# A change to a kernel

A Trainium2 kernel in Tile. Each change is traced through the code before it is run; then its result is given, and at the end why.

## The inputs

From the reference program:

~~~python
D_MODEL = 1024
BATCH = 1
SEQ = 1024
DEPTH = 2
NORM_EPS = 1e-6
GDN_HEADS = 4
GDN_HEAD_DIM = 128
GDN_WIDTH = GDN_HEADS * GDN_HEAD_DIM
GDN_CHUNK = 64
CONV_WIDTH = 4
GDN_COLS = 4 * GDN_WIDTH + 2 * GDN_HEADS
RWKV_HEADS = 8
RWKV_HEAD_DIM = 64
RWKV_WIDTH = RWKV_HEADS * RWKV_HEAD_DIM
DECAY_LORA = 64
AAA_LORA = 64
GATE_LORA = 128
RWKV_COLS = 3 * RWKV_WIDTH + DECAY_LORA + AAA_LORA + GATE_LORA
RWKV_GN_EPS = 64e-5
MIX_WIDTH = GDN_WIDTH + RWKV_WIDTH
LRU_WIDTH = D_MODEL
LRU_BLOCKS = 4
LRU_BLOCK = LRU_WIDTH // LRU_BLOCKS
LRU_C = 8.0
D_FF = -(-8 * D_MODEL // (3 * 256)) * 256
kernel_name = 'hybrid_gdn_rwkv7_rglru_block'
~~~

The reference program's inputs, by name, type and shape:

~~~text
x: float32 [1, 1024, 1024]
c: float32 [1, 1024]
norm_pre: float32 [2, 2, 1024]
norm_post: float32 [2, 2, 1024]
ada_w: float32 [2, 2, 1024, 3072]
ada_b: float32 [2, 2, 3072]
ffn_w_gate: float32 [2, 1024, 2816]
ffn_w_up: float32 [2, 1024, 2816]
ffn_w_down: float32 [2, 2816, 1024]
mix_w_in: float32 [1, 1024, 3848]
mix_w_out: float32 [1, 1024, 1024]
gdn_conv_w: float32 [1, 4, 1536]
gdn_a_log: float32 [1, 4]
gdn_dt_bias: float32 [1, 4]
gdn_norm_w: float32 [1, 128]
rwkv_mu: float32 [1, 1792]
rwkv_w0: float32 [1, 512]
rwkv_w2: float32 [1, 64, 512]
rwkv_a0: float32 [1, 512]
rwkv_a2: float32 [1, 64, 512]
rwkv_g2: float32 [1, 128, 512]
rwkv_k_k: float32 [1, 512]
rwkv_k_a: float32 [1, 512]
rwkv_r_k: float32 [1, 8, 64]
rwkv_ln_w: float32 [1, 512]
rwkv_ln_b: float32 [1, 512]
lru_w_in: float32 [1, 1024, 2048]
lru_conv_w: float32 [1, 4, 1024]
lru_conv_b: float32 [1, 1024]
lru_wa: float32 [1, 4, 256, 256]
lru_ba: float32 [1, 1024]
lru_wx: float32 [1, 4, 256, 256]
lru_bx: float32 [1, 1024]
lru_lambda: float32 [1, 1024]
lru_w_out: float32 [1, 1024, 1024]
~~~

## The kernel

This version passes the check below. Parts that the changes do not touch are left out, as marked.

~~~python
import math
from contextlib import ExitStack
from itertools import chain, cycle
import numpy as np
import concourse.bass as bass
import concourse.tile as tile
from concourse import mybir
from concourse._compat import with_exitstack
F32 = mybir.dt.float32
F32R = mybir.dt.float32r
F16 = mybir.dt.float16
BF16 = mybir.dt.bfloat16
AF = mybir.ActivationFunctionType
ALU = mybir.AluOpType
PSUM = bass.MemoryType.PSUM
DRAM = bass.MemoryType.DRAM
T, D, DFF = 1024, 1024, 2816
KD = D // 128
NF = DFF // 128
NORM_EPS = 1e-6
GN_EPS = 64e-5
EXPM05 = math.exp(-0.5)
PEK = (1, 3, 5, 7)
MIX0 = 12
FIRST_BG = 2
DEEP_F = 10
COUNTS = ((33, 24, 13), (25, 28, 25))
F_BANKS = ("mm", "mm", "es", "sb", "sa", "sa", "sa", "sb")
M_BANKS = ("mm", "mm", "es", "sa", "mm", "mm", "es", "sa")
G_TAGS = ("p",) * 6 + ("s1",) * 4 + ("cy",) * 6 + ("ar",) * 2 + ("s2",) * 2 + ("e",) * 2
RSCALE = 1024.0
NC32 = 832
G_LEVELS = 7
R_LEVELS = 6
NC16 = 128 + 64 + G_LEVELS * 128 + R_LEVELS * 64 + 512
def make_constants():
    p = np.arange(128)[:, None]
    f = np.arange(128)[None, :]
    f64 = np.arange(64)[None, :]
    q = p % 64
    ident = (p == f)
# ... lines 42 to 47 left out
    reset = np.broadcast_to(np.arange(512)[None, :] % 64 != 0, (128, 512))
    parts = [ident, ones, blk, incl, below, bk, i64]
    lev = [ident, i64]
    for n in range(G_LEVELS):
        s = 1 << n
        lev.append((p // (2 * s) == f // (2 * s)) & ((p // s) % 2 == 1) & ((f // s) % 2 == 0))
    for n in range(R_LEVELS):
        s = 1 << n
        lev.append((q // (2 * s) == f64 // (2 * s)) & ((f64 // s) % 2 == 1) & ((q // s) % 2 == 0))
    return np.concatenate([np.asarray(a, np.float32) for a in parts + lev + [reset]], 1)
class Block:
    def __init__(self, ctx, tc, a, out):
        self.ctx, self.tc, self.nc, self.a, self.out = ctx, tc, tc.nc, a, out
        self.n = 0
        self.run()
    def nm(self, s):
        self.n += 1
        return f"{s}_{self.n}"
    def pool(self, name, space=None):
        if space is None:
            return self.ctx.enter_context(self.tc.tile_pool(name=name, bufs=1))
        return self.ctx.enter_context(self.tc.tile_pool(name=name, bufs=1, space=space))
    def t(self, tag, shape, dt=F32, bufs=None):
        return self.pools[tag][0].tile(list(shape), dt, name=self.nm(tag), tag=tag, bufs=bufs or self.pools[tag][1])
    def tags(self, pool, **bufs):
        for k, b in bufs.items():
            self.pools[k] = (pool, b)
    def mm(self, out, lhsT, rhs, start=True, stop=True):
        self.nc.tensor.matmul(out, lhsT=lhsT, rhs=rhs, start=start, stop=stop)
    def tr(self, out, in_, n=128):
        self.nc.tensor.transpose(out, in_, self.ident[:n, :n])
    def act(self, out, in_, func, bias=0.0, scale=1.0, accum_out=None):
        if accum_out is not None:
            return self.nc.scalar.activation(out, in_, func, bias=bias, scale=scale, accum_out=accum_out)
        return self.nc.scalar.activation(out, in_, func, bias=bias, scale=scale)
    def split(self, full, tag, eng=None):
        hi, lo = self.pair(tag)
        self.nc.vector.tensor_copy(hi, full)
        (eng or self.nc.vector).tensor_tensor(lo, full, hi, ALU.subtract)
        return hi, lo
    def rsqrt(self, ps, scale, eps_col, tag="e"):
        n = ps.shape[-1]
        s = self.t(tag, [128, n])
        self.act(s, ps, AF.Identity, bias=eps_col, scale=scale)
        y = self.t(tag, [128, n])
        self.act(y, s, AF.Abs_reciprocal_sqrt)
        q = self.t(tag, [128, n])
        self.act(q, y, AF.Square)
        self.nc.vector.scalar_tensor_tensor(s, s, -0.5, q, ALU.mult, ALU.mult)
        self.nc.vector.scalar_tensor_tensor(q, s, 1.5, y, ALU.add, ALU.mult)
        return q
    def load_w(self, w, c0, nk=KD, n=128, tag=None):
        nc = self.nc
        step = 512 // n
        out = []
        for k0 in range(0, nk, step):
            m = min(step, nk - k0)
            wf = self.t(next(self.wtags), [128, step, n])[:, :m]
            nc.sync.dma_start(wf, w[k0 * 128:(k0 + m) * 128, c0:c0 + n].rearrange("(k p) c -> p k c", p=128))
            wh = self.t(tag or "wh", [128, step, n], F32R)[:, :m]
            wl = self.t(tag or "wl", [128, step, n], F32R)[:, :m]
            nc.scalar.copy(wh, wf)
            (nc.gpsimd if self.pool_lo and (self.pool_lo > 1 or k0) else nc.vector).tensor_tensor(wl, wf, wh, ALU.subtract)
            out += [(wh[:, k], wl[:, k]) for k in range(m)]
        return out
    def now(self, steps):
        while True:
            try:
                next(steps)
            except StopIteration as e:
                return e.value
    def together(self, tasks):
        done = [0] * len(tasks)
        left = list(range(len(tasks)))
        out = [None] * len(tasks)
        while left:
            j = min(left, key=lambda j: done[j] / tasks[j][1])
            try:
                next(tasks[j][0])
                done[j] += 1
            except StopIteration as e:
                out[j] = e.value
                left.remove(j)
        return out
    def gemm_fm(self, ps, w, xs):
        self.now(self.gemm_steps(ps, w, xs))
    def gemm_steps(self, ps, w, xs):
        nk = len(xs)
        for k in range(nk):
            (wh, wl), (xh, xl) = w[k], xs[k]
            self.mm(ps, wh, xh, start=(k == 0), stop=False)
            self.mm(ps, wh, xl, start=False, stop=False)
            self.mm(ps, wl, xh, start=False, stop=(k == nk - 1))
            yield
    def run(self):
        nc, a = self.nc, self.a
        self.pools = {}
        self.bg = iter(())
        self.abufs = iter(())
        self.wtags = cycle(("wf",))
        self.pool_lo = False
        self.c = self.pool("const")
        main = self.pool("main")
        self.tags(main, wf=2, wh=3, wl=3, ht=16, yx=9, sm1=6, ss=8, e=8, jk=1)
        psum = self.pool("psum", PSUM)
        self.tags(psum, mm=2, es=1, sa=3, sb=2)
        x1, x2, x3, mT = [self.dram(n) for n in ("x1", "x2", "x3", "mT")]
        with ExitStack() as self.ctx:
            self.tags(self.pool("start"), a0=6, k0=12, k1=1, wab=1)
            E = mybir.EngineType
            with self.tc.manual_schedule(engines={E.DVE, E.PE}):
                hs, AB, others = self.start()
            others()
            self.setup_constants()
            self.mixer_params(a["mix_w_in"][0])
        with ExitStack() as self.ctx:
            self.tags(self.pool("work"), p=12, ar=2, s1=8, cy=12, s2=4, st=2, gb=2, ad=4)
            rest = self.ctx
            with ExitStack() as self.ctx:
                self.tags(self.pool("mix"), lv=2, h16=5, ch=4, sg=2, gp=4, egc=3, **{f"S{i}": 1 for i in range(8)})
                hs, AB, late = self.mixer(a["x"][0], x1, mT, hs, AB)
            self.ctx = rest
            self.tags(self.pool("deep"), wd=6)
            self.layers(hs, AB, x1, x2, x3, late)
    def deepen(self):
        self.abufs = cycle((self.g2, self.w2a2, self.k16v))
        self.wtags = cycle(("wf",) * 2 + ("wd",) * 6)
    def pair(self, tag):
        if tag == "ar":
            u = self.t(tag, [128, 2, 512], F32R)
            return u[:, 0], u[:, 1]
        return self.t(tag, [128, 512], F32R), self.t(tag, [128, 512], F32R)
    def tick(self, n=1):
        for _ in range(n):
            next(self.bg, None)
    def drain(self):
        for _ in self.bg:
            pass
    def dram(self, name):
        return self.ctx.enter_context(self.tc.tile_pool(name="d" + name, bufs=1, space=DRAM)).tile([T, D], F32, name=name)
    def setup_constants(self):
        nc, a, c = self.nc, self.a, self.c
        k16 = c.tile([128, NC16], F16, name="k16")
        for j in range(0, NC16, 512):
            n = min(512, NC16 - j)
            st = self.t("k0", [128, 512])
            nc.sync.dma_start(st[:, :n], a["consts"][:, NC32 + j:NC32 + j + n])
            nc.vector.tensor_copy(k16[:, j:j + n], st[:, :n])
        self.id16 = k16[:, 0:128]
        self.k16v = k16[:, 0:1024].bitcast(F32)
        self.i64h = k16[:, 128:192]
        self.glev = [k16[:, 192 + 128 * n:320 + 128 * n] for n in range(G_LEVELS)]
        o = 192 + 128 * G_LEVELS
        self.reset = k16[:, NC16 - 512:]
        self.rlev = [k16[:, o + 64 * n:o + 64 * n + 64] for n in range(R_LEVELS)]
    def setup_columns(self):
        nc, a, c = self.nc, self.a, self.c
        rows = lambda ap, pat, **kw: ap.rearrange(pat, **kw)
        kt = self.t("k1", [128, 384])
        nc.sync.dma_start(kt, a["consts"][:, 128:512])
        k32 = c.tile([128, 448], F32, name="k32")
        nc.sync.dma_start(k32[:, 0:128], a["consts"][:, 0:128])
        nc.sync.dma_start(k32[:, 128:448], a["consts"][:, 512:NC32])
        kr = c.tile([128, 384], F32R, name="kr")
        nc.vector.tensor_copy(kr, kt)
# ... lines 213 to 215 left out
        ks = c.tile([128, 192], F32, name="ks")
        nc.gpsimd.tensor_scalar(ks[:, 0:128], self.ident, RSCALE, 0.0, ALU.mult, ALU.add)
        nc.gpsimd.tensor_scalar(ks[:, 128:192], self.i64, RSCALE, 0.0, ALU.mult, ALU.add)
        self.idents, self.i64s = ks[:, 0:128], ks[:, 128:192]
        dv = c.tile([128, 48], F32, name="dv")
        nc.vector.memset(dv[:, 40:48], -0.5)
        self.mhalf = dv[:, 40:48]
        cc = self.t("k0", [128, 128])
        nc.sync.dma_start(cc[0:8], a["c"].rearrange("o (k p) -> (o k) p", p=128))
        pcc = self.t("mm", [128, 512])
        self.tr(pcc[:, 0:8], cc[0:8], 8)
        sc = c.tile([128, 8], F32, name="sc")
        self.act(sc, pcc[:, 0:8], AF.Silu)
        self.sc = sc
        s1 = self.t("k0", [128, 128])
        nc.sync.dma_start(s1[0:32], rows(a["norm_pre"], "l s (k p) -> (l s k) p", p=128))
        nc.sync.dma_start(s1[32:128], rows(a["ada_b"], "l s (k p) -> (l s k) p", p=128))
        small = []
        s2 = self.t("k0", [128, 128])
        spec = [("rwkv_mu", "o (k p) -> (o k) p", 14), ("rwkv_w0", "o (k p) -> (o k) p", 4),
                ("rwkv_a0", "o (k p) -> (o k) p", 4), ("rwkv_k_k", "o (k p) -> (o k) p", 4),
# ... lines 237 to 241 left out
        for name, pat, n in spec:
            src = a[name].rearrange("o (k h) d -> (o k) (h d)", h=2) if pat is None else rows(a[name], pat, p=128)
            small.append((s2[r:r + n], src))
            off[name] = r
            r += n
        s3 = self.t("k0", [128, 128])
        r3 = 0
        off3 = {}
        for name in ("lru_conv_b", "lru_ba", "lru_bx", "lru_lambda"):
            small.append((s3[r3:r3 + 8], rows(a[name], "o (k p) -> (o k) p", p=128)))
            off3[name] = r3
            r3 += 8
        cols = c.tile([128, 288], F32, name="cols")
        pc = self.t("mm", [128, 512])
        self.pre = lambda l, s: cols[:, (2 * l + s) * 8:(2 * l + s) * 8 + 8]
        self.adab = lambda l, s: cols[:, 32 + (2 * l + s) * 24:32 + (2 * l + s) * 24 + 24]
        self.eps = {}
        for i, v in enumerate((4 * NORM_EPS, 512 * NORM_EPS ** 2, NORM_EPS, GN_EPS)):
            nc.vector.memset(dv[:, 32 + i:33 + i], v)
            self.eps[v] = dv[:, 32 + i:33 + i]
        def first():
            self.tr(pc[:, 0:128], s1)
            nc.vector.tensor_copy(cols[:, 0:128], pc[:, 0:128])
# ... lines 265 to 298 left out
    def softplus(self, x, n):
        nc = self.nc
        y = self.t("sm1", [128, n])
        self.act(y, x, AF.Abs)
        self.act(y, y, AF.Exp, scale=-1.0)
        l = self.softplus_rest(y, n)
        nc.vector.scalar_tensor_tensor(l, x, 0.0, l, ALU.max, ALU.add)
        return l
    def start(self):
        nc = self.nc
        first, others, small = self.setup_columns()
        ab = self.c.tile([128, 24], F32, name="ab00")
        A, B = ab[:, 16:24], ab[:, 0:8]
        xs, ss = [], []
        x = self.a["x"][0]
        def squares(t):
            xs.append(self.load_x(x, t))
            ss.append(self.t("sm1", [128, 2]))
            for j in range(2):
                self.square_sum(xs[t][j], ss[t][:, j:j + 1])
        def scaled(t):
            r = self.rstd(ss[t])
            for u in xs[t]:
                self.act(u, u, AF.Copy, scale=r)
# ... lines 323 to 327 left out
        accs, pts, sums, hs = {}, {}, {}, []
        def add(cb, k0):
            if k0 == 0:
                accs[cb] = self.t("k0", [128, 512]), self.t("k0", [128, 512]), self.t("sa", [128, 512])
# ... lines 332 to 344 left out
        def total(cb):
            acc, row, _ = accs.pop(cb)
            sums[cb] = self.ada_total(acc, row)
        def put(cb):
            self.ada_put(ab, sums.pop(cb), cb, 0, 0)
        def turn(k):
            pts[k] = self.turned_x(xs, k, ("mm", "sb"))
        def finish(ks):
            for k in ks:
                full = self.modulated(pts.pop(k), A, B, k)
                hs.append(self.split(full, "ht", nc.gpsimd if k % 2 else None))
# ... lines 356 to 379 left out
    def ada_add(self, acc, st, k):
        if k == 0:
            self.nc.vector.tensor_scalar(acc, st, self.sc[:, 0:1], 0.0, ALU.mult, ALU.add)
        else:
            self.nc.vector.scalar_tensor_tensor(acc, st, self.sc[:, k:k + 1], acc, ALU.mult, ALU.add)
    def ada_total(self, acc, row=None):
        ps = self.t("es", [128, 512])
        for m in range(4):
            sl = slice(m * 128, (m + 1) * 128)
            self.mm(ps[:, m:m + 1], acc[:, sl], self.ones[:, 0:1], stop=row is None)
            if row is not None:
                self.mm(ps[:, m:m + 1], row[0:1, sl], self.ones[0:1, 0:1], start=False)
        return ps
    def ada_put(self, ab, ps, cb, l, s):
        nc = self.nc
        nb = self.adab(l, s)
        nc.vector.tensor_tensor(ab[:, cb * 4:cb * 4 + 4], ps[:, 0:4], nb[:, cb * 4:cb * 4 + 4], ALU.add)
        if cb in (2, 3):
            o = 4 * cb - 8
            nc.vector.scalar_tensor_tensor(ab[:, 16 + o:20 + o], ab[:, 8 + o:12 + o], 1.0, self.pre(l, s)[:, o:o + 4], ALU.add, ALU.mult)
    def ada_steps(self, l, s, tag, blocks, res, gtag):
        nc, a = self.nc, self.a
        w = a["ada_w"][l, s]
        if 0 in blocks:
            ab = self.c.tile([128, 24], F32, name=f"ab{l}{s}")
        res["G"] = []
        for cb in blocks:
            acc = self.t(tag, [128, 512])
            for k in range(KD):
                st = next(self.abufs, None)
                if st is None:
                    st = self.t(tag, [128, 512])
                nc.sync.dma_start(st, w[k * 128:(k + 1) * 128, cb * 512:(cb + 1) * 512])
                self.ada_add(acc, st, k)
                yield
            if cb < 4:
                self.ada_put(ab, self.ada_total(acc), cb, l, s)
                if cb == 3:
                    res["A"], res["B"] = ab[:, 16:24], ab[:, 0:8]
            else:
                ps = self.t("es", [128, 512])
                o = (cb - 4) * 512
                br = self.t(tag, [128, 512])
                nc.sync.dma_start(br[0:1], a["ada_b"][l, s:s + 1, 2048 + o:2560 + o])
                nc.vector.tensor_tensor(acc[0:1], acc[0:1], br[0:1], ALU.add)
                self.mm(ps, self.ones, acc)
                wp = self.t(tag, [128, 512])
                nc.sync.dma_start(wp, a["norm_post"][l, s, o:o + 512].partition_broadcast(128))
                g = self.t(gtag, [128, 512])
                nc.vector.tensor_tensor(g, ps, wp, ALU.mult)
                res["G"].append(g)
            yield
    def load_x(self, x, t, tag="yx"):
        out = []
        for j in range(2):
            u = self.t(tag, [128, 512])
            self.nc.sync.dma_start(u, x[t * 128:(t + 1) * 128, j * 512:(j + 1) * 512])
            out.append(u)
        return out
    def rstd(self, ss):
        nc = self.nc
        r = self.t("sm1", [128, 1])
        nc.vector.tensor_tensor(r, ss[:, 0:1], ss[:, 1:2], ALU.add)
        nc.vector.tensor_scalar(r, r, 1.0 / D, NORM_EPS, ALU.mult, ALU.add)
        nc.gpsimd.tensor_tensor(r, r, self.mhalf[:, 0:1], ALU.pow)
        return r
    def square_sum(self, x, col):
        self.act(self.t("jk", [128, 512], BF16), x, AF.Square, accum_out=col)
    def normed(self, x, h):
        nc = self.nc
        xs = []
        for t in range(4):
            u = self.load_x(x, 4 * h + t)
            ss = self.t("sm1", [128, 2])
            for j in range(2):
                self.square_sum(u[j], ss[:, j:j + 1])
            r = self.rstd(ss)
            for j in range(2):
                nc.vector.tensor_scalar(u[j], u[j], r, 0.0, ALU.mult, ALU.add)
            xs.append(u)
        return xs
    def turned_x(self, xs, k, banks=("mm",)):
        ps = self.t(banks[k % len(banks)], [128, 512])
        for t in range(4):
            self.tr(ps[:, t * 128:(t + 1) * 128], xs[t][k // 4][:, (k % 4) * 128:(k % 4) * 128 + 128])
        return ps
    def modulated(self, ps, A, B, k):
        full = self.t("e", [128, 512])
        self.act(full, ps, AF.Identity, bias=B[:, k:k + 1], scale=A[:, k:k + 1])
        return full
    def to_h(self, xs, A, B):
        return [self.split(self.modulated(self.turned_x(xs, k), A, B, k), "ht") for k in range(KD)]
    def prenorm(self, x, h, A, B):
        return self.to_h(self.normed(x, h), A, B)
    def down(self, lhs, w, h, x_in, x_out, Gb, banks, xtag="yx", last=False, aside=None):
        nc = self.nc
        nk = w.shape[0] // 128
        ss = [self.t("ss", [128, 2]) for _ in range(4)]
        ys = [[None, None] for _ in range(4)]
        xs = None
        def prod(ps, g, w, t, k):
            (gh, gl), (wh, wl) = g, w
            sl = slice(t * 128, (t + 1) * 128)
            self.mm(ps, gh[:, sl], wh, start=(k == 0), stop=False)
            self.mm(ps, gh[:, sl], wl, start=False, stop=False)
            self.mm(ps, gl[:, sl], wh, start=False, stop=(k == nk - 1))
        def scaled(t, half):
            self.square_sum(ps[t], ss[t][:, half:half + 1])
            y = self.t("yx", [128, 512])
            nc.vector.tensor_tensor(y, ps[t], Gb[half], ALU.mult)
            ys[t][half] = y
        def finish(t):
            r = self.rstd(ss[t])
            xt = xs[t] if xs else self.load_x(x_in, 4 * h + t)
            for j in range(2):
                nc.vector.scalar_tensor_tensor(xt[j], ys[t][j], r, xt[j], ALU.mult, ALU.add)
                nc.sync.dma_start(x_out[(4 * h + t) * 128:(4 * h + t + 1) * 128, j * 512:(j + 1) * 512], xt[j])
        for half in range(2):
            ps = [self.t(banks[4 * half + t], [128, 512]) for t in range(4)]
            tail = []
            for k in range(nk):
                g = lhs(k)
                self.tick()
                if aside and half == 0 and k == nk // 2:
                    aside()
                in_tail = last and half == 1 and k >= nk - 7
                wp, = self.load_w(w[k * 128:(k + 1) * 128], half * 512, 1, 512, "ht" if in_tail else None)
                if in_tail:
                    tail.append((k, g, wp))
                else:
                    for t in range(4):
                        prod(ps[t], g, wp, t, k)
                if half == 1 and xtag != "yx" and k == min(nk - 1, 8):
                    xs = [self.load_x(x_in, 4 * h + t, xtag) for t in range(4)]
            for t in range(4):
                for k, g, wp in tail:
                    prod(ps[t], g, wp, t, k)
                scaled(t, half)
                if tail:
                    finish(t)
        if not last:
            for t in range(4):
                finish(t)
    def ffn(self, l, h, hs):
        nc, a = self.nc, self.a
        gs = []
        for f in range(NF):
            pg = self.t("mm", [128, 512])
            self.gemm_fm(pg, self.load_w(a["ffn_w_gate"][l], 128 * f), hs)
            pu = self.t("sa", [128, 512])
            self.gemm_fm(pu, self.load_w(a["ffn_w_up"][l], 128 * f), hs)
            g = self.t("e", [128, 512])
            self.act(g, pg, AF.Silu)
            nc.vector.tensor_tensor(g, pu, g, ALU.mult)
            gs.append(self.split(g, G_TAGS[f]))
            self.tick()
            if l == h == 0 and f == DEEP_F:
                self.deepen()
        return gs, a["ffn_w_down"][l]
    def lru(self, h, hs):
        nc, a = self.nc, self.a
        tt, stt, ts = nc.vector.tensor_tensor, nc.vector.scalar_tensor_tensor, nc.vector.tensor_scalar
        w = a["lru_w_in"][0]
        col = self.col
        E = lambda: self.t("e", [128, 512])
        if h == 0:
            n = self.t("sm1", [128, 8])
            ts(n, col["lru_lambda"], -1.0, 0.0, ALU.mult, ALU.add)
            sp = self.softplus(n, 8)
            self.cp = self.c.tile([128, 32], F32, name="cp")
            ts(self.cp[:, 0:8], sp, -4.0, 0.0, ALU.mult, ALU.add)
            ts(self.cp[:, 8:16], sp, -2.0, 0.0, ALU.mult, ALU.add)
            ts(self.cp[:, 16:24], col["lru_ba"], 0.5, 0.0, ALU.mult, ALU.add)
            ts(self.cp[:, 24:32], col["lru_bx"], 0.5, 0.0, ALU.mult, ALU.add)
            self.carry = self.c.tile([128, 8], F32, name="carry")
        def branch(b):
            out = []
            for m in (2 * b, 2 * b + 1):
                ps = self.now(self.proj(w, 1024 + 128 * m, hs))
                cv = self.with_tail(ps, m, h)
                y = self.conv(ps, cv, lambda j: col["lru_conv_w"][:, 8 * j + m:8 * j + m + 1], col["lru_conv_b"][:, m:m + 1], "cy")
                out.append((y, self.split(y, "s1")))
            return out
        ys = []
        nxt = branch(0)
        for b in range(4):
            xb, xp = zip(*nxt)
            if b < 3:
                nxt = branch(b + 1)
            ms = (2 * b, 2 * b + 1)
            rs, gs = [], []
            wb = [self.load_w(a[wn][0, b], 0, 2, 256) for wn in ("lru_wa", "lru_wx")]
            for i, m in enumerate(ms):
                for out, wn, o2 in ((rs, wb[0], 16), (gs, wb[1], 24)):
                    ps = self.t("sa", [128, 512])
                    self.gemm_fm(ps, [(x[:, 128 * i:128 * i + 128], y[:, 128 * i:128 * i + 128]) for x, y in wn], xp)
                    o = E()
                    self.act(o, ps, AF.Tanh, scale=0.5, bias=self.cp[:, o2 + m:o2 + m + 1])
                    out.append(o)
            zs = []
            for i, m in enumerate(ms):
                z = self.t("cy", [128, 512])
                ps = self.now(self.proj(w, 128 * m, hs))
                self.act(z, ps, AF.Square, scale=0.044715 ** 0.5)
                stt(z, z, 1.0, ps, ALU.add, ALU.mult)
                self.act(z, z, AF.Tanh, scale=(2 / math.pi) ** 0.5)
                stt(z, z, 1.0, ps, ALU.add, ALU.mult)
                zs.append(z)
            for i, m in enumerate(ms):
                stt(xb[i], gs[i], 1.0, xb[i], ALU.add, ALU.mult)
                self.act(gs[i], rs[i], AF.Exp, scale=self.cp[:, m:m + 1], bias=self.cp[:, m:m + 1])
                self.act(rs[i], rs[i], AF.Tanh, scale=self.cp[:, 8 + m:9 + m], bias=self.cp[:, 8 + m:9 + m])
            for r, g in zip(rs, gs):
                stt(r, g, 1.0, r, ALU.add, ALU.mult)
                stt(g, r, 2.0, r, ALU.add, ALU.mult)
                self.act(g, g, AF.Sqrt, scale=-1.0)
            for i, m in enumerate(ms):
                r, g = rs[i], gs[i]
                stt(xb[i], xb[i], 0.5, g, ALU.mult, ALU.mult)
                ts(r, r, 1.0, 0.0, ALU.add, ALU.add)
                nc.vector.tensor_tensor_scan(g, r, xb[i], 0.0 if h == 0 else self.carry[:, m:m + 1], ALU.mult, ALU.add)
                if h == 0:
                    nc.vector.tensor_copy(self.carry[:, m:m + 1], g[:, 511:512])
                stt(g, g, 0.5, zs[i], ALU.mult, ALU.mult)
                ys.append(self.split(g, "p" if m < 6 else "ar"))
        return ys, a["lru_w_out"][0]
    def layers(self, hs, AB, x1, x2, x3, late):
        out = self.out[0]
        subs = [(lambda h, hs: self.ffn(0, h, hs), x1, x2), (self.lru, x2, x3), (lambda h, hs: self.ffn(1, h, hs), x3, out)]
        ids = [(0, 1), (1, 0), (1, 1)]
        res = [dict() for _ in subs]
        for n, (body, x_in, x_out) in enumerate(subs):
            if n == 0:
                self.bg = chain(self.ada_steps(0, 1, "ad", (4, 5), res[0], "st"), self.ada_steps(1, 0, "ad", range(6), res[1], "gb"))
            else:
                self.bg = self.ada_steps(*ids[n + 1], "ad", range(6), res[n + 1], "st") if n + 1 < len(subs) else iter(())
            for h in range(2):
                self.pool_lo = n == 1
                gs, wd = body(h, hs)
                self.pool_lo = False
                nxt = []
                def aside():
                    if h == 0:
                        nxt.append(self.prenorm(x_in, 1, *AB))
                    elif n + 1 < len(subs):
                        self.drain()
                        nxt.append((res[n + 1]["A"], res[n + 1]["B"]))
                        nxt.append(self.prenorm(x_out, 0, *nxt[0]))
                if h == 0:
                    late()
                self.down(lambda k: gs[k], wd, h, x_in, x_out, res[n]["G"], F_BANKS[4:] + F_BANKS[:4],
                          "p", n + 1 == len(subs) and h == 1, aside)
                late = lambda: None
                if nxt:
                    hs = nxt[-1]
                    if h:
                        AB = nxt[0]
    def mixer(self, x, x_out, mT, hs, AB):
        nc, a, c = self.nc, self.a, self.c
        w = a["mix_w_in"][0]
        self.tails = c.tile([128, 26, 3], F32, name="tails")
        r0, r1 = {}, {}
        self.bg = chain(self.ada_steps(0, 0, "ad", (4, 5), r0, "gb"), self.ada_steps(0, 1, "ad", range(4), r1, None))
        self.S = {}
        self.pool_lo = 2
        groups = [(h, i) for h in range(2) for i in (0, 4, 1, 5, 2, 6, 3, 7)]
        one, two = {}, {}
        half = {}
        def inputs(n, hs):
            h, i = groups[n]
            if i == 0:
                if h:
                    hs = self.prenorm(x, h, *AB)
                self.hs = hs
                half["sc"] = self.gdn_scalars(hs, "mm" if h else "sa")
                yield
            if i < 4:
                return (yield from self.gdn(w, hs, half["sc"], i, h))
            if i == 4:
                half["lora"] = yield from self.rwkv_lora(w, hs, h)
            return (yield from self.rwkv(w, hs, *half["lora"], i - 4, h))
        def second(n, steps):
            h, i = groups[n]
            o = yield from steps
            nc.sync.dma_start(mT[i * 128:(i + 1) * 128, h * 512:(h + 1) * 512], o)
        self.hs = hs
        bg, self.bg = self.bg, iter(())
        for n in range(len(groups) + 2):
            if n == FIRST_BG:
                self.bg = bg
            if n == len(groups):
                self.drain()
                AB = r1["A"], r1["B"]
                hs = self.prenorm(x_out, 0, *AB)
            if n == MIX0:
                while len(r0["G"]) < 2:
                    self.tick()
                self.mix_out(0, x, x_out, mT, r0["G"], M_BANKS)
            tasks, kinds = [], []
            if n >= 2:
                kind = groups[n - 2][1] >= 4
                tasks.append((second(n - 2, two.pop(n - 2)()), COUNTS[kind][2]))
                kinds.append(2)
            if 1 <= n <= len(groups):
                kind = groups[n - 1][1] >= 4
                tasks.append((one.pop(n - 1)(), COUNTS[kind][1]))
                kinds.append(1)
            if n < len(groups):
                kind = groups[n][1] >= 4
                tasks.append((inputs(n, self.hs), COUNTS[kind][0]))
                kinds.append(0)
            for kind, res in zip(kinds, self.together(tasks)):
                if kind == 1:
                    two[n - 1] = res
                elif kind == 0:
                    one[n] = res
        self.pool_lo = False
        return hs, AB, lambda: self.mix_out(1, x, x_out, mT, r0["G"], F_BANKS)
    def mix_out(self, h, x, x_out, mT, Gb, banks):
        nc = self.nc
        kept = {}
        def lhs(k):
            if k not in kept:
                u = self.t("yx" if h and k < 2 else "e", [128, 512])
                nc.sync.dma_start(u, mT[k * 128:(k + 1) * 128, h * 512:(h + 1) * 512])
                if h == 0:
                    return self.split(u, "p")
                kept[k] = self.split(u, "ht" if k > 1 else "yx")
            return kept[k]
        self.down(lhs, self.a["mix_w_out"][0], h, x, x_out, Gb, banks)
    def mixer_params(self, w):
        nc, a, c = self.nc, self.a, self.c
        g2 = c.tile([128, 512], F32, name="g2")
        nc.sync.dma_start(g2, a["rwkv_g2"][0])
        w2a2 = c.tile([128, 512], F32, name="w2a2")
        nc.sync.dma_start(w2a2[0:64], a["rwkv_w2"][0])
        nc.sync.dma_start(w2a2[64:128], a["rwkv_a2"][0])
        wab = self.t("wab", [128, KD, 8])
        nc.sync.dma_start(wab, w[:, 2048:2056].rearrange("(k p) c -> p k c", p=128))
        wabr = c.tile([128, 2, KD, 8], F32R, name="wabr")
        nc.vector.tensor_copy(wabr[:, 0], wab)
        nc.vector.tensor_tensor(wabr[:, 1], wab, wabr[:, 0], ALU.subtract)
        hd = c.tile([128, 16], F32, name="hd")
        nc.sync.dma_start(hd[:, 0:4], a["gdn_a_log"][0].partition_broadcast(128))
        nc.sync.dma_start(hd[:, 4:8], a["gdn_dt_bias"][0].partition_broadcast(128))
        self.act(hd[:, 8:12], hd[:, 0:4], AF.Exp)
        self.g2, self.w2a2, self.wabr, self.hd = g2, w2a2, wabr, hd
    def with_tail(self, ps, idx, h):
        nc = self.nc
        cv = self.t("e", [128, 515])
        if h == 0:
            nc.vector.memset(cv[:, 0:3], 0.0)
        else:
            nc.vector.tensor_copy(cv[:, 0:3], self.tails[:, idx, :])
        self.act(cv[:, 3:515], ps, AF.Copy)
        if h == 0:
            nc.vector.tensor_copy(self.tails[:, idx, :], cv[:, 512:515])
        return cv
    def proj(self, w, c0, hs):
        ps = self.t("mm", [128, 512])
        yield from self.gemm_steps(ps, self.load_w(w, c0), hs)
        self.tick()
        return ps
    def conv(self, ps, cv, wcol, bias=0.0, tag="e"):
        nc = self.nc
        y = self.t(tag, [128, 512])
        self.act(y, ps, AF.Identity, scale=wcol(3), bias=bias)
        for j in range(3):
            nc.vector.scalar_tensor_tensor(y, cv[:, j:j + 512], wcol(j), y, ALU.mult, ALU.add)
        return y
    def head_sum(self, x, mat, scale=1.0, tag="e", bank="es", more=None):
        q = self.t(tag, [128, 512])
        self.act(q, x, AF.Square, scale=scale)
        if more is not None:
            self.nc.vector.tensor_tensor(q, q, more, ALU.add)
        ps = self.t(bank, [128, 512])
        self.mm(ps, mat, q)
        return ps
    def gdn_scalars(self, hs, bank="mm"):
        nc = self.nc
        ps = self.t(bank, [128, 512])
        wh, wl = self.wabr[:, 0], self.wabr[:, 1]
        for k in range(KD):
            self.mm(ps[0:8], wh[:, k], hs[k][0], start=(k == 0), stop=False)
            self.mm(ps[0:8], wh[:, k], hs[k][1], start=False, stop=False)
            self.mm(ps[0:8], wl[:, k], hs[k][0], start=False, stop=(k == KD - 1))
        ab = self.t("e", [128, 512])
        nc.vector.tensor_copy(ab[0:8], ps[0:8])
        pt = self.t("es", [128, 512])
        for t in range(4):
            self.tr(pt[:, t * 8:t * 8 + 8], ab[0:8, t * 128:(t + 1) * 128], 8)
# ... lines 771 to 780 left out
        pg = self.t("es", [128, 512])
# ... lines 782 to 791 left out
    def gdn(self, w, hs, sc, i, h):
        q = yield from self.gdn_inputs(w, hs, i, h)
        gp = self.gp
        def first():
            c = yield from self.gdn_first(q, sc, gp, i)
            return lambda: self.gdn_second(q, sc, c, i, h)
        return first
# ... lines 799 to 817 left out
        ps = (yield from self.proj(w, 1536 + 128 * i, hs))
        th = self.t("e", [128, 512])
        self.act(th, ps, AF.Tanh, scale=0.5)
        z = self.t("e", [128, 512])
        self.act(z, ps, AF.Identity, scale=self.hnw)
# ... lines 823 to 826 left out
    def inverse(self, lev, nlev, first, one16, one32, ones, prod, shape, turn):
        nc = self.nc
        pv = lambda ps: ps.rearrange("p (c n) -> p c n", n=shape[2])
        X = Z = None
        for n in range(nlev):
# ... lines 832 to 838 left out
            if n == 0:
                prod(pw, lv, None)
                yield
                X = self.t("h16", shape, F16)
                nc.vector.tensor_tensor(X, one16, pv(pw), ALU.subtract)
                Z = self.t("h16", shape, F16)
# ... lines 845 to 848 left out
            Y = self.t("h16", shape, F16)
# ... lines 850 to 855 left out
            X = self.t(("s1" if turn else "cy") if last else "h16", shape, F32 if last else F16)
# ... lines 857 to 860 left out
            Z = self.t("h16", shape, F16)
# ... lines 862 to 865 left out
        R = self.t("h16", shape, F16)
# ... lines 867 to 869 left out
        pd = self.t("sa", [128, 512])
# ... lines 871 to 877 left out
    def gdn_first(self, q, sc, gp, i):
# ... lines 879 to 903 left out
        def prod(ps, x, y):
            for t in range(4):
                self.mm(tl(ps, t), x[:, t], self.id16 if y is None else y[:, t])
        Z = yield from self.inverse(self.glev, G_LEVELS, e, bc(self.id16), bc(self.ident), bc(self.idents), prod, S4, False)
# ... lines 908 to 914 left out
        pb = bank()
# ... lines 916 to 942 left out
    def gdn_second(self, q, sc, carry, i, h):
# ... lines 944 to 949 left out
        if h == 0:
            S = self.t(f"S{i}", [128, 128])
            nc.vector.memset(S, 0.0)
            self.S[i] = S
        for t in range(4):
            S = self.S[i]
# ... lines 956 to 978 left out
    def shifted(self, ps, idx, j, h, tag):
        nc = self.nc
        cv = self.with_tail(ps, idx, h)
        y = self.t(tag, [128, 512])
        self.act(y, ps, AF.Identity, scale=self.omu[:, j:j + 1])
        nc.vector.scalar_tensor_tensor(y, cv[:, 2:514], self.col["rwkv_mu"][:, j:j + 1], y, ALU.mult, ALU.add)
        return y
    def rwkv_lora(self, w, hs, h):
        nc = self.nc
        wdad = self.shifted((yield from self.proj(w, 2056 + 1536, hs)), 24, 12, h, "st")
        self.act(wdad[0:64], wdad[0:64], AF.Tanh)
        sgd = self.shifted((yield from self.proj(w, 2056 + 1664, hs)), 25, 13, h, "st")
        self.act(sgd, sgd, AF.Tanh, scale=0.5)
        nc.vector.tensor_scalar(sgd, sgd, 0.5, 0.5, ALU.mult, ALU.add)
        return sgd, wdad
    def rwkv_inputs(self, w, hs, sgd, wdad, p, h):
        nc = self.nc
        tt, stt, ts = nc.vector.tensor_tensor, nc.vector.scalar_tensor_tensor, nc.vector.tensor_scalar
# ... lines 997 to 999 left out
        E = lambda: self.t("e", [128, 512])
# ... lines 1001 to 1004 left out
        pa = self.t("es", [128, 512])
        self.mm(pa, self.w2a2[64:128, sl], wdad[64:128])
        ta = E()
        self.act(ta, pa, AF.Tanh, scale=0.5, bias=cl(self.ha0))
        ts(lw, lw, -0.5 * EXPM05, -0.5 * EXPM05, ALU.mult, ALU.add)
        G = E()
# ... lines 1011 to 1014 left out
        self.act(G, G, AF.Exp, scale=-1.0)
# ... lines 1016 to 1021 left out
        ar = self.t("ar", [128, 8, 2, 64])
# ... lines 1023 to 1035 left out
        pb = self.t("es", [128, 512])
# ... lines 1037 to 1041 left out
    def rwkv(self, w, hs, sgd, wdad, p, h):
        q = yield from self.rwkv_inputs(w, hs, sgd, wdad, p, h)
        def first():
            c = yield from self.rwkv_first(q)
            return lambda: self.rwkv_second(q, c, sgd, p, h)
        return first
    def rwkv_first(self, q):
        nc = self.nc
        ar, bt, kt, v, bo, egc = q
# ... lines 1051 to 1055 left out
        def each(ps, f, g, n=64):
            for c in range(8):
                for j in hh:
                    self.mm(ps[j, c * n:c * n + n], f(j, c), g(j, c))
# ... lines 1060 to 1072 left out
        def turned(x, tag):
            ps = bank()
            for i in range(4):
                self.tr(ps[:, i * 128:i * 128 + 128], x[:, i * 128:i * 128 + 128])
            yield
            y = self.t(tag, S8)
            yv, pv = y.rearrange("p (i e) n -> p i e n", e=2), ps.rearrange("p (i h n) -> p i h n", h=2, n=64)
            for e in (0, 1):
                for h in (0, 1):
                    nc.scalar.copy(yv[hh[h], :, e], pv[hh[e], :, h])
            return y
        ab, abq = yield from masked(bt, ("s1", "cy"))
        def prod(ps, x, y):
            each(ps, lambda j, c: x[j, c], (lambda j, c: self.i64h[j]) if y is None else (lambda j, c: y[j, c]))
        Z = yield from self.inverse(self.rlev, R_LEVELS, ab, bc(self.i64h), bc(self.i64), bc(self.i64s), prod, S8, True)
# ... lines 1088 to 1090 left out
        pu = bank()
# ... lines 1092 to 1095 left out
        py = bank()
# ... lines 1097 to 1107 left out
    def rwkv_second(self, q, carry, sgd, p, h):
        nc = self.nc
        ar, bt, kt, v, bo, egc = q
# ... lines 1111 to 1115 left out
        if h == 0:
            S = self.t(f"S{key}", [128, 64])
            nc.vector.memset(S, 0.0)
            self.S[key] = S
        for c in range(8):
            S = self.S[key]
# ... lines 1122 to 1155 left out
        pg = self.t("sb", [128, 512])
# ... lines 1157 to 1159 left out
INS = ["x", "c", "norm_pre", "norm_post", "ada_w", "ada_b", "ffn_w_gate", "ffn_w_up", "ffn_w_down",
# ... lines 1161 to 1164 left out
@with_exitstack
def block_kernel(ctx, tc, ins, out):
    Block(ctx, tc, ins, out)
def kernel(**inputs):
# ... lines 1169 to 1172 left out
    for name in INS + ["consts"]:
        arr = np.ascontiguousarray(make_constants() if name == "consts" else inputs[name])
        arrays[f"in_{name}_dram"] = arr
        aps[name] = nc.dram_tensor(f"in_{name}_dram", arr.shape, mybir.dt.from_np(arr.dtype), kind="ExternalInput").ap()
    out = nc.dram_tensor("out_0_dram", (1, T, D), F32, kind="ExternalOutput").ap()
# ... lines 1178 to 1182 left out
~~~

## The check

Each version is built for the chip and then run in the instruction-level simulator with its race detector on. The run must end, and the outputs must be finite and agree with the reference within bounds. A version can fail by a data race, a semaphore race, a deadlock, NaN or inf, wrong values, a read of memory that it has not written, or a refusal by the build. The simulator fills memory that was never written with NaN and refuses most reads of bytes that still belong to an earlier tile. Tile gives a tile its slot at its first write; tiles of one tag take their slots in the order in which the code first writes them, while other ready work may be reordered; a deadlock over slots is found when the kernel is built.

## Change 1, to the kernel above

~~~diff
--- before.py
+++ after.py
@@ -23,7 +23,7 @@
 PEK = (1, 3, 5, 7)
 MIX0 = 12
 FIRST_BG = 2
-DEEP_F = 10
+AHEAD = 6
 COUNTS = ((33, 24, 13), (25, 28, 25))
 F_BANKS = ("mm", "mm", "es", "sb", "sa", "sa", "sa", "sb")
 M_BANKS = ("mm", "mm", "es", "sa", "mm", "mm", "es", "sa")
@@ -72,8 +72,8 @@
     def tags(self, pool, **bufs):
         for k, b in bufs.items():
             self.pools[k] = (pool, b)
-    def mm(self, out, lhsT, rhs, start=True, stop=True):
-        self.nc.tensor.matmul(out, lhsT=lhsT, rhs=rhs, start=start, stop=stop)
+    def mm(self, out, lhsT, rhs, start=True, stop=True, more=False):
+        self.nc.tensor.matmul(out, lhsT=lhsT, rhs=rhs, start=start, stop=stop, skip_group_check=more)
     def tr(self, out, in_, n=128):
         self.nc.tensor.transpose(out, in_, self.ident[:n, :n])
     def act(self, out, in_, func, bias=0.0, scale=1.0, accum_out=None):
@@ -152,6 +152,7 @@
         psum = self.pool("psum", PSUM)
         self.tags(psum, mm=2, es=1, sa=3, sb=2)
         x1, x2, x3, mT = [self.dram(n) for n in ("x1", "x2", "x3", "mT")]
+        self.gd = self.dram("gd", 2 * NF * 2 * 128, 512)
         with ExitStack() as self.ctx:
             self.tags(self.pool("start"), a0=6, k0=12, k1=1, wab=1)
             E = mybir.EngineType
@@ -183,8 +184,8 @@
     def drain(self):
         for _ in self.bg:
             pass
-    def dram(self, name):
-        return self.ctx.enter_context(self.tc.tile_pool(name="d" + name, bufs=1, space=DRAM)).tile([T, D], F32, name=name)
+    def dram(self, name, n=T, m=D):
+        return self.ctx.enter_context(self.tc.tile_pool(name="d" + name, bufs=1, space=DRAM)).tile([n, m], F32, name=name)
     def setup_constants(self):
         nc, a, c = self.nc, self.a, self.c
         k16 = c.tile([128, NC16], F16, name="k16")
@@ -498,7 +499,7 @@
             ps = [self.t(banks[4 * half + t], [128, 512]) for t in range(4)]
             tail = []
             for k in range(nk):
-                g = lhs(k)
+                g = lhs(k, half)
                 self.tick()
                 if aside and half == 0 and k == nk // 2:
                     aside()
@@ -520,22 +521,130 @@
         if not last:
             for t in range(4):
                 finish(t)
-    def ffn(self, l, h, hs):
+    def ffn(self, l, hs, x_in, AB):
         nc, a = self.nc, self.a
-        gs = []
+        tt = nc.vector.tensor_tensor
+        E = lambda: self.t("e", [128, 512])
+        Y = lambda: self.t("yx", [128, 512])
+        f32 = lambda x: x.bitcast(F32)
+        flat = lambda x: x.rearrange("p k c -> p (k c)")
+        b11, b21 = hs[:4], hs[4:]
+        b22, t1, t2, t3, t4 = ([] for _ in range(5))
+        raw, kept = {}, {}
+        def parts(full, eng=None):
+            wh = self.t("wh", [128, 4, 128], F32R)
+            wl = self.t("wl", [128, 4, 128], F32R)
+            nc.scalar.copy(flat(wh), full)
+            (eng or nc.vector).tensor_tensor(flat(wl), full, flat(wh), ALU.subtract)
+            return wh, wl
+        def product(ps, w, xs, start):
+            wh, wl = w
+            for k in range(4):
+                xh, xl = xs[k]
+                self.mm(ps, wh[:, k], xh, start=start and k == 0, stop=False, more=not start)
+                self.mm(ps, wh[:, k], xl, start=False, stop=False, more=not start)
+                self.mm(ps, wl[:, k], xh, start=False, stop=k == 3, more=not start)
+        def fetch(name, f):
+            w = a[name][l]
+            out = []
+            for k0 in (0, 4):
+                t = self.t(next(self.wtags), [128, 4, 128])
+                nc.sync.dma_start(t, w[k0 * 128:(k0 + 4) * 128, 128 * f:128 * f + 128].rearrange("(k p) c -> p k c", p=128))
+                out.append(flat(t))
+            return out
+        def first(f):
+            raw[f] = a11, a12 = fetch("ffn_w_gate", f)
+            pa = self.t("mm", [128, 512])
+            product(pa, parts(a11, nc.gpsimd), b11, True)
+            c1 = E()
+            nc.scalar.copy(c1, pa)
+            product(pa, parts(a12, nc.gpsimd), b21, False)
+            s0 = E()
+            self.act(s0, pa, AF.Silu)
+            kept[f] = c1, s0
+        def operands():
+            xs = self.normed(x_in, 1)
+            tags = iter(("p",) * 12 + ("s1",) * 8 + ("cy",) * 12 + ("s2",) * 4 + ("ar",) * 2)
+            def split(full, n):
+                hi, lo = self.pair(next(tags)) if n == "ar" else (self.t(next(tags), [128, 512], F32R) for _ in range(2))
+                nc.scalar.copy(hi, full)
+                return hi, lo
+            for k in range(4):
+                v12 = self.modulated(self.turned_x(xs, k), *AB, k)
+                v22 = self.modulated(self.turned_x(xs, k + 4), *AB, k + 4)
+                (h1, l1), (h2, l2) = b11[k], b21[k]
+                d1 = E()
+                tt(d1, v12, f32(h1), ALU.subtract)
+                tt(d1, d1, f32(l1), ALU.subtract)
+                tt(v12, v22, v12, ALU.subtract)
+                d2 = E()
+                tt(d2, v22, d1, ALU.subtract)
+                for full, out in ((d1, t1), (d2, t2), (v12, t3), (v22, b22), (None, t4)):
+                    if full is None:
+                        tt(d2, f32(h2), d2, ALU.subtract)
+                        tt(d2, d2, f32(l2), ALU.add)
+                        full = d2
+                    if out is t4 and k > 1:
+                        hi, lo = self.pair("ar")
+                    else:
+                        hi, lo = self.t(next(tags), [128, 512], F32R), self.t(next(tags), [128, 512], F32R)
+                    nc.scalar.copy(hi, full)
+                    (nc.gpsimd if out in (t3, b22) else nc.vector).tensor_tensor(lo, full, hi, ALU.subtract)
+                    out.append((hi, lo))
+        def second(f):
+            a11, a12 = raw[f]
+            a21, a22 = fetch("ffn_w_up", f)
+            s1, s2, s3, s4 = E(), E(), E(), E()
+            nc.gpsimd.tensor_tensor(s1, a21, a22, ALU.add)
+            tt(s2, s1, a11, ALU.subtract)
+            nc.gpsimd.tensor_tensor(s3, a11, a21, ALU.subtract)
+            tt(s4, a12, s2, ALU.subtract)
+            c1, s0 = kept[f]
+            pb = self.t("es", [128, 512])
+            product(pb, parts(s2), t2, True)
+            u2 = Y()
+            tt(u2, pb, c1, ALU.add)
+            pd = self.t("sb", [128, 512])
+            product(pd, parts(s1), t1, True)
+            pc = self.t("sa", [128, 512])
+            product(pc, parts(s3), t3, True)
+            u3 = Y()
+            tt(u3, pc, u2, ALU.add)
+            tt(u3, pd, u3, ALU.add)
+            kept[f] = s0, s4, a22, u2, u3, pc, pd
+        def third(f):
+            s0, s4, a22, u2, u3, pc, pd = kept.pop(f)
+            product(pd, parts(s4), b22, False)
+            y = Y()
+            tt(y, pd, u2, ALU.add)
+            self.act(y, y, AF.Silu)
+            tt(u3, u3, y, ALU.mult)
+            product(pc, parts(a22, nc.gpsimd), t4, False)
+            tt(u2, pc, u2, ALU.add)
+            tt(u2, u2, s0, ALU.mult)
+            for h, g in ((1, u3), (0, u2)):
+                hi, lo = self.pair("yx")
+                nc.scalar.copy(hi, g)
+                tt(lo, g, hi, ALU.subtract)
+                for n, x in enumerate((hi, lo)):
+                    nc.sync.dma_start(self.gpart(h, f, n), f32(x))
+        first(0)
+        operands()
+        first(1)
         for f in range(NF):
-            pg = self.t("mm", [128, 512])
-            self.gemm_fm(pg, self.load_w(a["ffn_w_gate"][l], 128 * f), hs)
-            pu = self.t("sa", [128, 512])
-            self.gemm_fm(pu, self.load_w(a["ffn_w_up"][l], 128 * f), hs)
-            g = self.t("e", [128, 512])
-            self.act(g, pg, AF.Silu)
-            nc.vector.tensor_tensor(g, pu, g, ALU.mult)
-            gs.append(self.split(g, G_TAGS[f]))
+            second(f)
+            if f + 2 < NF:
+                first(f + 2)
+            third(f)
             self.tick()
-            if l == h == 0 and f == DEEP_F:
-                self.deepen()
-        return gs, a["ffn_w_down"][l]
+    def gpart(self, h, f, n):
+        r = ((h * NF + f) * 2 + n) * 128
+        return self.gd[r:r + 128]
+    def load_g(self, h, f):
+        hi, lo = self.pair(G_TAGS[f])
+        for n, x in enumerate((hi, lo)):
+            self.nc.sync.dma_start(x.bitcast(F32), self.gpart(h, f, n))
+        return hi, lo
     def lru(self, h, hs):
         nc, a = self.nc, self.a
         tt, stt, ts = nc.vector.tensor_tensor, nc.vector.scalar_tensor_tensor, nc.vector.tensor_scalar
@@ -605,31 +714,50 @@
         return ys, a["lru_w_out"][0]
     def layers(self, hs, AB, x1, x2, x3, late):
         out = self.out[0]
-        subs = [(lambda h, hs: self.ffn(0, h, hs), x1, x2), (self.lru, x2, x3), (lambda h, hs: self.ffn(1, h, hs), x3, out)]
+        subs = [(0, x1, x2), (None, x2, x3), (1, x3, out)]
         ids = [(0, 1), (1, 0), (1, 1)]
         res = [dict() for _ in subs]
-        for n, (body, x_in, x_out) in enumerate(subs):
+        for n, (l, x_in, x_out) in enumerate(subs):
             if n == 0:
                 self.bg = chain(self.ada_steps(0, 1, "ad", (4, 5), res[0], "st"), self.ada_steps(1, 0, "ad", range(6), res[1], "gb"))
+                late()
+                self.deepen()
             else:
                 self.bg = self.ada_steps(*ids[n + 1], "ad", range(6), res[n + 1], "st") if n + 1 < len(subs) else iter(())
+            gs = {}
+            if l is not None:
+                self.ffn(l, hs, x_in, AB)
             for h in range(2):
-                self.pool_lo = n == 1
-                gs, wd = body(h, hs)
-                self.pool_lo = False
+                if l is None:
+                    self.pool_lo = True
+                    ys, w = self.lru(h, hs)
+                    self.pool_lo = False
+                    lhs = lambda k, half: ys[k]
+                else:
+                    w = self.a["ffn_w_down"][l]
+                    for f in range(AHEAD if h == 0 else 0):
+                        gs[0, f] = self.load_g(0, f)
+                    def lhs(k, half):
+                        if half == 0 and h == 0 and k + AHEAD < NF:
+                            gs[0, k + AHEAD] = self.load_g(0, k + AHEAD)
+                        g = gs[h, k]
+                        if half == 1 and h == 0 and k >= 2:
+                            gs[1, k - 2] = self.load_g(1, k - 2)
+                        return g
+                    if h == 1:
+                        for f in (NF - 2, NF - 1):
+                            gs[1, f] = self.load_g(1, f)
                 nxt = []
                 def aside():
                     if h == 0:
-                        nxt.append(self.prenorm(x_in, 1, *AB))
+                        if l is None:
+                            nxt.append(self.prenorm(x_in, 1, *AB))
                     elif n + 1 < len(subs):
                         self.drain()
                         nxt.append((res[n + 1]["A"], res[n + 1]["B"]))
                         nxt.append(self.prenorm(x_out, 0, *nxt[0]))
-                if h == 0:
-                    late()
-                self.down(lambda k: gs[k], wd, h, x_in, x_out, res[n]["G"], F_BANKS[4:] + F_BANKS[:4],
-                          "p", n + 1 == len(subs) and h == 1, aside)
-                late = lambda: None
+                self.down(lhs, w, h, x_in, x_out, res[n]["G"], F_BANKS[4:] + F_BANKS[:4],
+                          "p" if l is None else "yx", n + 1 == len(subs) and h == 1, aside)
                 if nxt:
                     hs = nxt[-1]
                     if h:
@@ -698,13 +826,13 @@
     def mix_out(self, h, x, x_out, mT, Gb, banks):
         nc = self.nc
         kept = {}
-        def lhs(k):
+        def lhs(k, half):
             if k not in kept:
-                u = self.t("yx" if h and k < 2 else "e", [128, 512])
+                u = self.t("e", [128, 512])
                 nc.sync.dma_start(u, mT[k * 128:(k + 1) * 128, h * 512:(h + 1) * 512])
                 if h == 0:
                     return self.split(u, "p")
-                kept[k] = self.split(u, "ht" if k > 1 else "yx")
+                kept[k] = self.split(u, "p" if k < 6 else "s1")
             return kept[k]
         self.down(lhs, self.a["mix_w_out"][0], h, x, x_out, Gb, banks)
     def mixer_params(self, w):
~~~

### Trace

1. The hunks in order.
- Constants: `DEEP_F` goes, `AHEAD = 6` comes.
- `mm` gains `more`, passed as `skip_group_check`.
- `run` adds the DRAM tile `gd`, 11264 x 512 F32. `dram` takes a shape.
- `down` calls `lhs(k, half)`.
- `ffn` is rewritten over both sequence halves. Among the tags it touches are `e`, `yx`, `wf`/`wd`, `wh`/`wl`, `p`, `s1`, `cy`, `s2`, `ar` and PSUM tags `mm`, `es`, `sb`, `sa`. `gpart` and `load_g` move G through `gd`.
- `layers`: `late()` and `deepen()` run before the first `ffn`; G comes from DRAM; `xtag` is `"yx"` for ffn layers.
- `mix_out`: `kept` moves to `p`/`s1`, and `u` is always `e`.

2. Algebra. Let A = [gate k0-3, gate k4-7; up k0-3, up k4-7] and B = [b11 v12; b21 v22]. The code forms S1=A21+A22, S2=S1-A11, S3=A11-A21, S4=A12-S2. In `operands`, d1=v12-b11 (T1), d2=v22-d1 (T2) and v12 becomes v22-v12 (T3). The last entry `None` turns d2 into b21-T2 (T4), after t2 has been split.
 - gate h0 = A11·b11 + A12·b21, in `pa`.
 - u2 = S2·T2 + c1.
 - up h1: u3 = S3·T3 + u2 + S1·T1.
 - gate h1: y = S1·T1 + S4·b22 + u2.
 - up h0: S3·T3 + A22·T4 + u2.
 Substituting, gate h1 reduces to A11·B12 + A12·B22, and up h0 to A21·B11 + A22·B21. The pairs `(1, u3), (0, u2)` then match the halves. Values are correct.

3. Accumulation after a read. `product(pa, ..., True)` closes at k=3, `nc.scalar.copy(c1, pa)` reads, then `product(..., False)` adds. Could the bits be lost? The Trainium skill's PSUM page says a `first_mm` matmul clears them, over its bank and quadrants, and so does a PE transpose of 1- or 2-byte elements; the transposes here are all F32. Each [128,512] F32 tile is 2048 bytes, one whole bank, held until the last product. `pa` keeps `mm`, `pd` keeps `sb`, `pc` keeps `sa` until `third`. `first(f+2)` takes only `mm`, and ticks take `es`. The add waits for the copy by the dependency on the tile. `more=not start` skips the group check on exactly the reopened products.

4. Operand slots. There are 4 values of k, 5 outputs, 2 tiles each: 40. Those for t4 at k=2,3 use `pair("ar")` twice, leaving 36 singles. The iterator gives 12 `p` + 8 `s1` + 12 `cy` + 4 `s2` = 36 before its two `ar` entries, so those are never drawn. Each equals its tag's buffer count, and `ar=2` holds both pairs. The local `split` is never called. Earlier holders (`kept` of `late`, or the lru's ys) have their last reads earlier in the code.

5. `e` has 8 slots. At `second(0)`: c1 and s0 of f=0 and f=1 are live (4), plus s1..s4, making 8 exactly. Does `first(2)` find room? s1, s2, s3 end with their `parts`/subtractions and c1 of f=0 ends at `tt(u2, pb, c1, ...)`, all earlier. At `second(10)`, s4 and s0 of f=9 ended in `third(9)`, so again 4+4. At f=21 no `first` follows, so fewer. In `operands`: 2 kept + v12, v22, d1, d2 = 6.

6. `yx` has 9 slots. `normed` holds 8 in `operands` and nothing else of that tag is live. In a trip: u2, u3, y, then two pairs, 7. In `down` with `xtag="yx"`, 8 ys stay live and `load_x` wants 2. xt[0] takes the ninth; does xt[1] block for ever? The `scalar_tensor_tensor` for j=0 needs only ys[t][0], r and xt[0], so it runs and releases ys[t][0] to xt[1]. No cycle. In the last `down`, `finish(t)` comes inside half 1, with fewer alive.

7. Raw weights. The cycle has 2 `wf` + 6 `wd`, so tile i has a slot at the latest once tile i-8 and those before it have ended. Order: first(0) 0,1; first(1) 2,3; second(0) 4,5; first(2) 6,7; second(1) 8,9; first(3) 10,11; second(2) 12,13. Tile 8 has a slot once 0 has ended, last read in `second(0)`. Tile 10 has a slot at the latest once 2 has ended, last read in `second(1)`, before `first(3)`. Tile 13 has a slot at the latest once 5, a22 of f=0, last read in `third(0)`, and those before it have ended. Closed. `wh`/`wl` are consumed in order by the product that follows each `parts`.

8. Earlier `late()` and `deepen()`. `operands` reads x1 rows 512 up, written by `mix_out(1)`; `late()` precedes `ffn`. `deepen` turns g2, w2a2 and k16 columns 0-1023 into buffers. Their mixer readers all come earlier in the code, and `reset` sits in the last 512 columns. `mix_out(1)` keeps 6 pairs in `p` (12) and 2 in `s1` (4 of 8), with hs in all 16 `ht`. No overlap.

9. Background steps. Each block takes 9 ticks, using `es` at ticks 9, 18, 27, ... `late` ticks 1-16: its half 0, which holds `es`, covers 1-8; tick 9 falls in half 1 on `sa,sa,sa,sb`. ffn covers 17-38, with `pb` read at once. `down` half 0 covers 39-60 on `sa`/`sb`. Half 1 covers 61-82 while `es` is held, with uses at 63 and 72. Does that lock up? `ad` then holds acc4, wp4, acc5, br5; br5 is freed by its add, for wp5. The held `es` tile ends at `scaled(2, 1)`, which needs none of these. The second `st` G appears at tick 18, before `down`. The first `gb` G comes at tick 63, after `late` has read the old ones. Closed.

10. G through DRAM. Row index ((h*22+f)*2+n)*128 peaks at (87)*128 = 11136, +128 = 11264, the tile's height. `third` writes all 22 f for both halves before any `load_g`. h=0, half 0: 6 preloaded, k=0 loads 6, k=15 loads 21. In half 1, k=2 loads gs[1,0] over gs[0,0], last read at k=0; k=21 loads gs[1,19]. gs[1,20] and gs[1,21] follow at h=1. G_TAGS asks 12 `p`, 8 `s1`, 12 `cy`, 2 `ar`, 4 `s2`, 4 of 8 `e`. The aside's `modulated` uses the other four `e`. The order of the DRAM write and read follows from tracked access to the tile `gd`. The skill's DMA page demands a completion wait there, and the tracked dependency supplies it.

11. Legality. GpSimd operands (`a11`, `a21`, `v12`, `hi` among them) are all SBUF. DVE sums take one PSUM input each. DMAs bitcast F32R to F32 on the tile side, so no cast is asked of the sync queue. A matmul then reads as F32R bytes that a DMA wrote as F32. The bytes were rounded by `nc.scalar.copy(hi, g)` and the F32R output of `tt(lo, ...)`, so values hold. Whether the build wants a rounding producer, the Trainium skill does not say.

12. Control in `layers`. For l not None and h=0, `nxt` stays empty and hs is kept. At h=1, `aside` drains and prenorms x_out half 0 into `ht`, whose old hs ended in `first(21)`. AB passes on through nxt[0]. In the last `down` the tail takes 14 of 16 `ht`. Keys gs[1, 0..21] all exist.

13. Weighing. No printed line gives a race, a slot cycle or a wrong sum. The riskiest new access is the F32R reload through `gd`, closed for values by the rounding copies before the store and for order by the tracked tile. The second risk is the reopened PSUM groups, closed by bank ownership. The forecast is a pass, with a build refusal over the bitcast DMA as the main doubt.

Verdict before the run: it passes the check (chance of passing: 73 in 100).

### Result

The version passed the check.

## Why change 1 passed

A near version deadlocked:

~~~text
DeadlockException: Deadlock detected!
Tile es_2887_12842 (needed by I-12846, InstMatmult from kernel.py::76) is waiting for a slot of tag 'es' of pool 'psum' (bufs=1); all of that tag's slots are held by es_2816_12603.
Tile ht_2834_12662 (needed by I-12664, InstTensorCopy from kernel.py::85) is waiting for a slot of tag 'ht' of pool 'main' (bufs=16); all of that tag's slots are held by ht_2645_11763, ht_2646_11764, ht_2649_11774, ht_2650_11775, ht_2653_11785, ht_2654_11786, ht_2657_11796, ht_2658_11797, ht_2661_11807, ht_2662_11808, ht_2665_11818, ht_2666_11819, ht_2669_11829, ht_2670_11830, ht_2673_11840, ht_2674_11841.
[cut]
~~~

From that version to this one (the hunks that bear on the fault; 5 others are left out):

~~~diff
--- before.py
+++ after.py
@@ -829,9 +829,9 @@
         def lhs(k, half):
             if k not in kept:
-                u = self.t("yx" if h and k < 2 else "e", [128, 512])
+                u = self.t("e", [128, 512])
                 nc.sync.dma_start(u, mT[k * 128:(k + 1) * 128, h * 512:(h + 1) * 512])
                 if h == 0:
                     return self.split(u, "p")
-                kept[k] = self.split(u, "ht" if k > 1 else "yx")
+                kept[k] = self.split(u, "p" if k < 6 else "s1")
             return kept[k]
         self.down(lhs, self.a["mix_w_out"][0], h, x, x_out, Gb, banks)
~~~

The tightest place is `mix_out(1)`, because `layers` now runs `late()` before `self.ffn`. At that point `hs` fills all 16 `ht` slots, and `first(f)` reads its pairs up to f=21, later in the code. The line that keeps this right is `kept[k] = self.split(u, "p" if k < 6 else "s1")`. It uses 12 of 12 `p` slots and 4 of 8 `s1` slots, and neither tag holds anything still to be read there.

The near version had `"ht" if k > 1 else "yx"`. Its message shows `ht_2834_12662`, wanted by a tensor copy at kernel.py::85 (likely the `tensor_copy(hi, full)` in `split`, for `kept[2]`), with all 16 slots held by `ht_2645` to `ht_2674`, likely `hs`. Those slots are freed only by FFN matmuls that follow `late()`. The `down` sums then cannot finish. `es_2816_12603` is likely their `es` bank, and `es_2887_12842` likely the background request at tick 9.

Before change 1 the same `"ht"` line was safe, because `late()` followed `body(h, hs)`, whose matmuls had finished with `hs`. The rule comes from the message and the code: a slot is freed only when its tile's last access is over, and for `hs` that is a read.

Five hunks between the two versions are not printed, and the message says nothing of `skip_group_check`, so this pair of runs does not show whether the flag is needed.

The trace in hindsight. Step 8 decided it: "6 pairs in `p` (12) and 2 in `s1` (4 of 8), with hs in all 16 `ht`" counts `ht`, on which the near version locked, and the two tags that `kept` uses instead. It named the counts without saying that the old tags would have locked. Recounted: 36 single operands in step 4, 8 `e` slots in step 5, the peak row 11136 in step 10, and `es` ticks 63 and 72 in step 9. The pass settles for build and simulator step 11's doubt about F32R bytes written by a bitcast DMA, and that the reopened sums of step 3 are accepted with the flag. It settles neither for the chip.

To carry over. When a deferred step is moved ahead of the code that last reads a set of tiles, recount every tag that the moved step takes against the tiles still to be read, and check that none of its slots waits for a reader that now comes after it.
